# A change to a kernel

A Trainium2 kernel in raw Bass. Each change is traced through the code before it is run; then its result is given, and at the end why.

## The inputs

From the reference program:

~~~python
D_MODEL = 1024
BATCH = 1
SEQ = 256
DEPTH = 1
CHUNK = 64
N_META = 16
HEAD_DIM = 64
Q_BLOCK = 128
POOL_WINDOWS = (2, 4, 8, 16)
N_POOL_GROUPS = 4
POOL_WIDTH = D_MODEL // 4
POOL_GROUP = POOL_WIDTH // N_POOL_GROUPS
FOX_HEADS = (3 * D_MODEL // 8) // HEAD_DIM
FOX_WIDTH = FOX_HEADS * HEAD_DIM
SB_HEADS = (3 * D_MODEL // 8) // HEAD_DIM
SB_WIDTH = SB_HEADS * HEAD_DIM
MIX_WIDTH = POOL_WIDTH + FOX_WIDTH + SB_WIDTH
IN_WIDTH = POOL_WIDTH + 3 * FOX_WIDTH + FOX_HEADS + 3 * SB_WIDTH
IN_SPLITS = (
    POOL_WIDTH,
    POOL_WIDTH + FOX_WIDTH,
    POOL_WIDTH + 2 * FOX_WIDTH,
    POOL_WIDTH + 3 * FOX_WIDTH,
    POOL_WIDTH + 3 * FOX_WIDTH + FOX_HEADS,
    POOL_WIDTH + 3 * FOX_WIDTH + FOX_HEADS + SB_WIDTH,
    POOL_WIDTH + 3 * FOX_WIDTH + FOX_HEADS + 2 * SB_WIDTH,
)
D_FF = ((8 * D_MODEL // 3 + 255) // 256) * 256
EPS = 1e-6
DEPTH_2 = 2
D_FF_2 = 4 * D_MODEL
CONV_CH = D_MODEL // 2
CONV_WIDTH = 31
ATTN_HEAD_DIM = 64
MOBA_BLOCK = 256
def setup_inputs(seed=0):
    out = dict(first_inputs(seed))
    for name, value in second_inputs(seed + 1).items():
        if name != "x":
            out[name + "_2"] = value
    return out
def setup_inputs(seed=0):
    import zlib
    import numpy as np
    out = dict(_drawn_inputs(seed))
    spreads = {}
    factors = {'mix_norm_2': 2.914,
     'ab_ln_g_2': 13.902,
     'ab_ln_b_2': 29.233,
     'c_conv_b_2': 22.279,
     'c_b_r_2': 64.0,
     'c_b_i_2': 28.981,
     'mlp_norm_2': 5.035}
    for name, (base, spread) in spreads.items():
        noise = np.random.default_rng([zlib.crc32(name.encode()), seed]).standard_normal(out[name].shape)
        drawn = base * np.exp(spread * noise) if base else spread * noise
        out[name] = __import__('jax').numpy.asarray(drawn.astype(out[name].dtype))
    for name, factor in factors.items():
        out[name] = (out[name] * factor).astype(out[name].dtype)
    return out
~~~

## The kernel

This version passes the check below. Parts that the changes do not touch are left out, as marked.

~~~python
from contextlib import ExitStack
import concourse.bass as bass
from concourse import mybir
F32 = mybir.dt.float32
F32R = mybir.dt.float32r
ALU = mybir.AluOpType
ACT = mybir.ActivationFunctionType
AX = mybir.AxisListType.X
P = 128
DM = 1024
KC = DM // P
SEQ = 256
NMETA = 16
T1 = NMETA + SEQ
STRIDE_A, PAD_A = 320, 32
# ... lines 16 to 20 left out
HD = 64
QSCALE = HD ** -0.5
# ... lines 23 to 29 left out
CONV_X = SEQ + SHIFTS * (CONV_Q - 1)
LRU_T = 4
LRU_C = 8.0
FF1 = 2816 // P
# ... lines 34 to 39 stand in the diff
IN1 = 0
OUT1 = IN1 + 20
MLP1 = OUT1 + KC
IN2 = MLP1 + 3 * FF1
MLP2 = IN2 + 20 + KC
IN3 = MLP2 + 2 * FF2
OUT3 = IN3 + 16
MLP3 = OUT3 + KC
# ... lines 48 to 63 left out
IN2_FIRST = (0, 4, 2, 6, 1, 5, 3, 7, 8, 12, 16)
# ... lines 65 to 69 left out
CONV_CHUNK = 3
CAT2_STEP = {12: 0, 13: 1, 15: 2, 16: 3, 17: 4, 18: 5}
OUT2_STEP = {13: 0, 14: 1, 16: 2, 17: 3, 18: 4}
# ... lines 73 to 82 stand in the diff
E_MLP1 = E_IN1 + 20
E_IN2 = E_MLP1 + 2 * FF1
E_MLP2 = E_IN2 + 20
E_IN3 = E_MLP2 + FF2
E_MLP3 = E_IN3 + 16
(ACC_OUT1, ACC_MLP1, ACC_OUT2, ACC_MLP2, ACC_OUT3, ACC_MLP3) = range(6)
(A_NORM1, A_MIX1, A_NORM2, A_MIX0, A_CAT2, A_MLP0, A_MIXC, A_LRU, A_MLPC) = range(9)
# ... lines 90 to 97 stand in the diff
       ("c_conv_w_2", LRU_T * KC), ("ab_conv_w_2", CONV_T * CONV_C), ("forget", FOX_HEADS * KC))
COL = {name: sum(n for _, n in PAR[:i]) for i, (name, _) in enumerate(PAR)}
PAR_N = sum(n for _, n in PAR)
# ... lines 101 to 115 left out
def build(nc, slabs, xT, par_in, fbias_in, poolw_in, gatew_in, convw_in, out):
    with ExitStack() as ctx:
        def sb(name, shape, dt=F32):
            return ctx.enter_context(nc.sbuf_tensor(name, shape, dt))
        def sem(name):
            return ctx.enter_context(nc.semaphore(name))
        bank = [ctx.enter_context(nc.psum_tensor(f"bank{i}", [P, 512], F32)) for i in range(8)]
        gemm_bank = bank[0:2]
        acc_bank = bank[2:6]
        stat_bank = bank[6]
        aux_bank = bank[7]
        def half(b, j):
            return b[:, SEQ * (j % 2):SEQ * (j % 2) + SEQ]
        def slot_bank(u):
# ... lines 130 to 135 stand in the diff
        whi = sb("whi", [P, R, KC, P], F32R)
        wlo = sb("wlo", [P, R, KC, P], F32R)
        h = sb("h", [P, KC, T1])
        af = sb("af", [P, KC, SEQ])
        sb("pad_a", [P, PAD_A])
        ahi = sb("ahi", [P, KC * STRIDE_A], F32R)
        alo = sb("alo", [P, KC * STRIDE_A], F32R)
        sq = sb("sq", [P, KC, T1])
        gg, half_gb = sb("gg", [P, KC]), sb("half_gb", [P, 2 * CONV_C])
        std = sb("std", [P, T1])
        rstd = sb("rstd", [P, T1])
        r1, ln_r = sb("r1", [P, SEQ]), sb("ln_r", [P, SEQ])
        proj = sb("proj", [P, 20, T1])
        sb("pad_hid", [P, PAD_A])
        hidhi = sb("hidhi", [P, 4, SEQ], F32R)
        hidlo = sb("hidlo", [P, 4, SEQ], F32R)
# ... lines 152 to 160 left out
        eps2 = sb("eps2", [P, 1])
# ... lines 162 to 176 left out
        hid, hid2 = y[:, 0:2, :], y[:, 2:4, :]
# ... lines 178 to 184 left out
        place = [0]
# ... lines 186 to 204 left out
        raw_loaded = [sem(f"raw_loaded{s}") for s in range(R)]
        piece_loaded = [[sem(f"piece_loaded{b}_{i}") for i in range(PIECES)] for b in range(2)]
        piece_hi, piece_lo = sem("piece_hi"), sem("piece_lo")
        hi_done, lo_done, slab_used = sem("hi_done"), sem("lo_done"), sem("slab_used")
        gemm_evac, acc_ready, prod_ready = sem("gemm_evac"), sem("acc_ready"), sem("prod_ready")
# ... lines 210 to 213 left out
        sq_ready, sum_ready, stat_ready, rstd_ready = sem("sq_ready"), sem("sum_ready"), sem("stat_ready"), sem("rstd_ready")
        plain_sq, plain_sum, plain_stat = sem("plain_sq"), sem("plain_sum"), sem("plain_stat")
        af_ready, ahi_ready, alo_ready = sem("af_ready"), sem("ahi_ready"), sem("alo_ready")
        act_hid, hid_hi, hid_lo = sem("act_hid"), sem("hid_hi"), sem("hid_lo")
# ... lines 218 to 242 left out
        dve_chain, act_chain, pool_chain = sem("dve_chain"), sem("act_chain"), sem("pool_chain")
# ... lines 244 to 252 left out
        def chunk(buf, k, lo=0, in1=False):
            c = STRIDE_A * k + (SHIFTED_IN1 if in1 else SHIFTED).get(k, 0)
            return buf[:, c + lo:c + T1]
        def acc_place(m, j):
# ... lines 257 to 262 stand in the diff
            return chunk(ahi, k, NMETA), chunk(alo, k, NMETA)
        block = ctx.enter_context(nc.Block())
        @block.sync
        def _(sp):
# ... lines 267 to 272 left out
            with sp.Fori(1, NSLABS // R) as it:
                for s in range(R):
                    sp.wait_ge(lo_done, it * R + (s + 1 - R))
                    sp.dma_start(raw[:, s, :, :], slabs[it * R + s]).then_inc(raw_loaded[s], 16)
            for n in range(NSLABS // R * R, NSLABS):
                sp.wait_ge(lo_done, n + 1 - R)
                sp.dma_start(raw[:, n % R, :, :], slabs[n]).then_inc(raw_loaded[n % R], 16)
# ... lines 280 to 284 left out
        def _(pool):
            n = [0]
            def step(ins):
                n[0] += 1
                ins.then_inc(pool_chain, 1)
                pool.wait_ge(pool_chain, n[0])
# ... lines 291 to 293 left out
            def pair_sums(i, lo=NMETA, n=KC // 2):
                for j in range(n):
                    pool.wait_ge(sq_ready, KC * i + 2 * j + 2)
                    a = sq[:, 2 * j, lo:]
                    pool.tensor_tensor(a, a, sq[:, 2 * j + 1, lo:], ALU.add).then_inc(sum_ready, 1)
            def add_chunk(i, a, b, done=None):
                pool.wait_ge(sq_ready, KC * i + b + 1)
                ins = pool.tensor_tensor(sq[:, a, NMETA:], sq[:, a, NMETA:], sq[:, b, NMETA:], ALU.add)
                if done:
                    ins.then_inc(done, 1)
                else:
                    step(ins)
            def six_and_two(i):
                for a, b in ((0, 1), (2, 3), (0, 2), (4, 5)):
# ... lines 308 to 313 stand in the diff
            pool.memset(flg, 0.0).then_inc(fl_zero, 1)
            step(pool.memset(fl_sel, 0.0))
            for i in range(-2, 4):
                ins = pool.affine_select(out=fl_sel, in_=fl_sel, compare_op=ALU.not_equal, fill=1.0, base=-FL_M * i,
# ... lines 318 to 344 left out
            pool.wait_ge(gemm_evac, E_IN1 + 1 + IN1_ORDER.index(PU + 1))
            u_ = proj[:, PU:PU + 2, :]
            step(pool.tensor_tensor(win[:, :, 1:], u_[:, :, 1:], u_[:, :, 0:T1 - 1], ALU.add))
            step(pool.tensor_tensor(win2[:, :, 3:], win[:, :, 3:], win[:, :, 1:T1 - 2], ALU.add))
            step(pool.tensor_tensor(win[:, 1, 7:], win2[:, 1, 7:], win2[:, 1, 3:T1 - 4], ALU.add))
            pool.tensor_tensor(win2[:, 1, 15:], win[:, 1, 15:], win[:, 1, 7:T1 - 8], ALU.add).then_inc(pool_d, 1)
# ... lines 351 to 357 stand in the diff
            pool.tensor_tensor(t8[:, 0, :], t8[:, 0, :], t8[:, 1, :], ALU.add).then_inc(plain_sum, 1)
            for i in range(CONV_C):
# ... lines 360 to 374 left out
            pool.tensor_tensor(sq[:, 4, NMETA:], sq[:, 5, NMETA:], cv[:, 0, :], ALU.add).then_inc(ln_sum, 1)
# ... lines 376 to 378 left out
            step(pool.tensor_tensor(sq[:, 5, NMETA:], sq[:, 6, NMETA:], sq[:, 2, NMETA:], ALU.add))
            pool.wait_ge(ln_sq, 4)
            pool.tensor_tensor(sq[:, 6, NMETA:], sq[:, 5, NMETA:], sq[:, 3, NMETA:], ALU.add).then_inc(ln_sum, 1)
# ... lines 382 to 393 stand in the diff
            add_chunk(N_FINAL, 4, 5, sum_ready)
        @block.scalar
        def _(act):
# ... lines 397 to 404 left out
            def split(n, q=0):
                act.wait_ge(raw_loaded[n % R], 16 * (n // R + (1 if n % R >= 2 else 0) + q))
                if n >= R:
                    act.wait_ge(slab_used, n + R * q - R + 1)
                act.activation(whi[:, n % R, :, :], raw[:, n % R, :, :], ACT.Copy).then_inc(hi_done, 1)
            def split_ahead(n, q=0):
                if n not in EARLY and n + LOOKAHEAD < NSLABS:
                    split(n + LOOKAHEAD, q)
# ... lines 413 to 417 left out
            def residual_squares(i, j):
                if i == N_MIX0:
                    for k in (j, j + 1):
                        act.activation(sq[:, k, NMETA:], h[:, k, NMETA:], ACT.Square, scale=gg[:, k:k + 1]).then_inc(sq_ready, 1)
                else:
                    act.activation(sq[:, j:j + 2, NMETA:], h[:, j:j + 2, NMETA:], ACT.Square).then_inc(sq_ready, 2)
            def residual_hi(i, lo=NMETA):
                for k in range(KC):
                    act.wait_ge(h_ready, KC * (i - 1) + k + 1)
# ... lines 427 to 433 stand in the diff
            def squares(lo=NMETA):
                for k in range(0, KC, 2):
                    act.activation(sq[:, k:k + 2, lo:], h[:, k:k + 2, lo:], ACT.Square).then_inc(sq_ready, 2)
# ... lines 437 to 440 left out
            def inverse_root(dst, tmp, src, n, least=eps):
                link(act.activation(tmp, src, ACT.Ln, bias=least[:, 0:1], scale=1.0 / n))
                return act.activation(dst, tmp, ACT.Exp, scale=-0.5)
            def norm_factor(i, src, lo=NMETA):
                act.wait_ge(stat_ready, i + 1)
                inverse_root(rstd[:, lo:], std[:, lo:], src, DM).then_inc(rstd_ready, 1)
# ... lines 447 to 449 left out
            def values(i, dst, bank):
                act.wait_ge(vT, i + 1)
                act.activation(vtok[:, 0:2, dst:dst + P], bank[:, 0:2 * P].rearrange("p (a b) -> p a b", a=2), ACT.Copy)
                act.activation(vtok[0:NMETA, 2, dst:dst + P], bank[0:NMETA, 2 * P:3 * P], ACT.Copy).then_inc(v_ready, 1)
# ... lines 454 to 482 left out
            for i in range(PIECES):
                act.wait_ge(x_loaded[i], 16)
                for k in (2 * i, 2 * i + 1):
                    g = GAIN[N_NORM1] + k
                    act.activation(chunk(ahi, k, 0, True), h[:, k, :], ACT.Copy, scale=par[:, g:g + 1]).then_inc(ahi_ready, 1)
# ... lines 488 to 514 left out
            for u in range(ROW1_SLOT + KC):
# ... lines 516 to 545 left out
                if u in FOX_STAT:
                    p = FOX_STAT[u]
                    act.wait_ge(hstat, p + 1)
                    inverse_root(sq[:, p, NMETA:], sq[:, p, NMETA:], half(stat_bank, p), HD).then_inc(hstd, 1)
# ... lines 550 to 559 left out
                if u in SB_STAT:
                    p = SB_STAT[u]
                    act.wait_ge(sb_stat, p + 1)
                    inverse_root(sq[:, 3 + p, NMETA:], sq[:, 3 + p, NMETA:], sbs_bank[p], HD).then_inc(sb_std, 1)
# ... lines 564 to 576 left out
            def swiglu(f, n, q=0, row=True):
                split_ahead(n, 3 * q)
                act.wait_ge(gemm_evac, E_MLP1 + 2 * f + 1 + 8 * q)
                act.activation(hid[:, f % 2, :], hidg[:, f % 2, :], ACT.Silu).then_inc(act_hid, 1)
# ... lines 581 to 583 left out
                act.activation(hidhi[:, hid_buf(f, FF1 - 1), :], hid2[:, f % 2, :], ACT.Copy).then_inc(hid_hi, 1)
# ... lines 585 to 594 left out
            swiglu(FF1 - 3, IN2 - 10)
            swiglu(FF1 - 2, IN2 - 7, row=False)
            swiglu(FF1 - 1, IN2 - 5)
            split_ahead(IN2 - 2)
# ... lines 599 to 610 stand in the diff
                    act.activation(sq[:, k, NMETA:], proj[:, 4 + k, NMETA:], ACT.Sigmoid).then_inc(glu, 1)
            exp_ln_tables()
            act.wait_ge(plain_stat, 1)
            act.wait_ge(rstd_ready, RS0[N_MIX0] + 1)
            inverse_root(r1[:, :], std[:, NMETA:], half(stat_bank, 1), DM).then_inc(rstd_ready, 1)
            n = IN2 + len(IN2_FIRST)
            for u in range(MOBA_U + 3):
# ... lines 618 to 621 left out
                if u % 2 == 0:
                    if 1 <= u // 2 <= MOBA_S:
                        transposed(u // 2 - 1, FOX_S, moba_copies)
                    if u == LN_VAR_STEP + 1:
                        act.wait_ge(ln_log, 1)
                        act.activation(ln_r[:, :], std[:, NMETA:], ACT.Exp, scale=-0.5).then_inc(ln_std, 1)
                    if u in PAIR_STEP:
                        pair = PAIR_STEP[u]
                        act.wait_ge(o_ready, FOX_S + 2 * pair + 2)
                        act.activation(af[:, PAIR_CHUNK[pair], :], aux_bank[:, 0:SEQ], ACT.Copy).then_inc(af_ready, 1)
# ... lines 632 to 643 left out
                if u in (1, 3, 5):
                    i = u // 2 + 1
                    act.wait_ge(conv_summed, i)
                    act.activation(cv[:, GLU_ORDER[i], :], half(acc_bank[3], i), ACT.Copy).then_inc(conv, 1)
                if u == LN_MEAN_STEP:
                    for k in range(CONV_C):
                        act.wait_ge(ln_dev, k + 1)
                        act.activation(sq[:, k, NMETA:], cv[:, k, :], ACT.Square).then_inc(ln_sq, 1)
                if u == max(IN2_STEP):
                    act.wait_ge(slab_used, OUT2)
# ... lines 654 to 667 left out
            for i in range(max(CAT2_STEP.values()) + 1, KC):
                if i == KC - 1:
                    act.wait_ge(o_ready, FOX_S + MOBA_S)
                    act.activation(af[:, PAIR_CHUNK[3], :], aux_bank[:, 0:SEQ], ACT.Copy).then_inc(af_ready, 1)
# ... lines 672 to 675 left out
            link(act.activation(lam[:, 0, :], par[:, COL["c_lambda_2"]:COL["c_lambda_2"] + KC], ACT.Abs))
            link(act.activation(lam[:, 1, :], lam[:, 0, :], ACT.Exp, scale=-1.0))
            act.activation(lam[:, 2, :], lam[:, 1, :], ACT.Ln, bias=1.0).then_inc(lam_ln, 1)
# ... lines 679 to 700 stand in the diff
                split_ahead(base + 2 * FF2 - 2)
            squared_relu_mlp(MLP2, E_MLP2)
            residual_hi(N_MIXC)
            split_early(IN3)
            norm_factor(N_MIXC, stat_bank[:, 0:SEQ])
            def gates(k):
                act.wait_ge(lru_sum, k + 1)
                for g, (dst, name) in enumerate(((sq[:, k, NMETA:], "c_b_r_2"), (y[:, k, :], "c_b_i_2"))):
                    b = COL[name] + k
                    act.activation(dst, half(acc_bank[k % 4], g), ACT.Sigmoid, bias=par[:, b:b + 1]).then_inc(lru_gate, 1)
# ... lines 711 to 713 left out
                act.activation(t8[:, k, :], sq[:, k, NMETA:], ACT.Tanh, scale=lam[:, 0, k:k + 1]).then_inc(lru_tanh, 1)
            def gelus(j0, j1):
                act.wait_ge(gemm_evac, E_IN3 + KC + j1)
                act.activation(proj[:, j0:j1, NMETA:], proj[:, j0:j1, NMETA:], ACT.Gelu_apprx_tanh).then_inc(lru_gelu, j1 - j0)
            for i in range(2 * KC):
                if IN3 + i < OUT3 - 1:
                    split_ahead(IN3 + i)
                if i < KC:
                    w, b = COL["c_conv_w_2"] + KC * (LRU_T - 1) + i, COL["c_conv_b_2"] + i
                    act.wait_ge(gemm_evac, E_IN3 + i + 1)
# ... lines 724 to 741 left out
            for j in range(KC):
                if j == 2:
                    act.wait_ge(slab_used, OUT3)
# ... lines 745 to 748 left out
                    gelus(6, KC)
            split_ahead(MLP3 - 1)
# ... lines 751 to 757 stand in the diff
                g = GAIN[N_FINAL] + k
                act.activation(af[:, k, :], h[:, k, NMETA:], ACT.Copy, scale=par[:, g:g + 1]).then_inc(scaled, 1)
            norm_factor(N_FINAL, half(aux_bank, 0))
        @block.vector
        def _(dve):
# ... lines 763 to 767 left out
            def split(n, q=0):
                dve.wait_ge(hi_done, n + 1 + R * q)
                dve.tensor_tensor(wlo[:, n % R, :, :], raw[:, n % R, :, :], whi[:, n % R, :, :].bitcast(F32),
                                  ALU.subtract).then_inc(lo_done, 1)
            def split_ahead(n, q=0):
                if n not in EARLY_LO and n + LOOKAHEAD < NSLABS:
                    split(n + LOOKAHEAD, q)
# ... lines 775 to 778 left out
            def operand_lo(s, k):
                dve.wait_ge(ahi_ready, KC * s + k + 1)
                hi, lo = row_operand(s, k)
                dve.tensor_tensor(lo, af[:, k, :], hi.bitcast(F32), ALU.subtract).then_inc(alo_ready, 1)
# ... lines 783 to 789 left out
            def acc_add(m, n, i, s):
                for j in range(KC):
# ... lines 792 to 795 left out
                    else:
                        dve.wait_ge(slab_used, n + 1)
                    dve.tensor_tensor(h[:, j, NMETA:], acc_place(m, j), h[:, j, NMETA:], ALU.add)\
                       .then_inc(h_ready, 1)
# ... lines 800 to 808 stand in the diff
            def maxima(s, s0, keys, biased):
                n = keys[s % 2]
# ... lines 811 to 844 left out
            for i in range(PIECES):
                for b in range(2):
# ... lines 847 to 851 left out
                    dve.tensor_tensor(wlo[w], raw[w], whi[w].bitcast(F32), ALU.subtract)\
                       .then_inc(lo_done if i == PIECES - 1 else piece_lo, 1)
                for k in (2 * i, 2 * i + 1):
                    residual_lo(N_NORM1, A_NORM1, k, 0)
            def quad_sum(j):
                dve.wait_ge(sum_ready, 2 * j + 2)
                a = sq[:, 4 * j, :]
                dve.tensor_tensor(a, a, sq[:, 4 * j + 2, :], ALU.add).then_inc(quad_ready, 1)
            split(2)
            dve.wait_ge(fl_parts, 1)
            dve.tensor_scalar(fl_part, acc_bank[1][:, 0:T1], 1.0, None, ALU.mult).then_inc(fl_copied, 1)
# ... lines 863 to 892 left out
            for u in range(ROW1_SLOT + KC):
# ... lines 894 to 928 left out
                if u == 7:
                    dve.wait_ge(pool_mixed, 1)
                    for c in range(2):
                        g = COL["pool_scale"] + c
                        dve.tensor_scalar(af[:, c, :], half(aux_bank, c), par[:, g:g + 1], None, ALU.mult).then_inc(af_ready, 1)
# ... lines 934 to 951 left out
            dve.wait_ge(rstd_ready, RS0[N_NORM2] + 1)
            def swiglu(f, n, q=0, row=True):
                dve.wait_ge(slab_used, n + 1 + 12 * q)
                src = aux_bank if f == 1 else gemm_bank[0]
                dve.tensor_tensor(hidg[:, f % 2, :], src[:, NMETA:T1], rstd[:, NMETA:], ALU.mult).then_inc(gemm_evac, 1)
                split_ahead(n, 3 * q)
                dve.wait_ge(slab_used, n + 2 + 12 * q)
                dve.tensor_tensor(hidu[:, f % 2, :], gemm_bank[1][:, NMETA:T1], rstd[:, NMETA:], ALU.mult).then_inc(gemm_evac, 1)
                dve.wait_ge(gemm_evac, E_MLP1 + 2 * f + 2 + 8 * q)
                dve.wait_ge(act_hid, f + 1 + 4 * q)
                dve.tensor_tensor(hid2[:, f % 2, :], hidu[:, f % 2, :], hid[:, f % 2, :], ALU.mult).then_inc(prod_ready, 1)
                if f == FF1 - 1:
                    split_ahead(n + 1, 3 * q)
                dve.wait_ge(hid_hi, f + 1 + 4 * q)
# ... lines 966 to 977 left out
            swiglu(FF1 - 4, IN2 - 13)
            swiglu(FF1 - 3, IN2 - 10)
            swiglu(FF1 - 2, IN2 - 7, row=False)
            swiglu(FF1 - 1, IN2 - 5)
# ... lines 982 to 987 stand in the diff
                    dve.wait_ge(rstd_ready, RS0[N_MIX0] + 2)
                g = COL["final_norm"] + k
                dve.scalar_tensor_tensor(h[:, k, NMETA:], h[:, k, NMETA:], par[:, g:g + 1], r1[:, :],
                                         ALU.mult, ALU.mult).then_inc(h_final, 1)
# ... lines 992 to 997 stand in the diff
                    z = zpad[:, k, t:t + SEQ]
                    if t == 0:
                        link(dve.tensor_scalar(cv[:, k, :], z, par[:, w:w + 1], None, ALU.mult))
                    elif t < CONV_T - 1:
                        link(dve.scalar_tensor_tensor(cv[:, k, :], z, par[:, w:w + 1], cv[:, k, :], ALU.mult, ALU.add))
                    else:
                        dve.scalar_tensor_tensor(cv[:, k, :], z, par[:, w:w + 1], cv[:, k, :], ALU.mult, ALU.add)\
                           .then_inc(conv_taps, 1)
# ... lines 1006 to 1012 stand in the diff
                slope = 2.0 ** (-8.0 * (2 * (s // 2) + hd + 1) / MOBA_HEADS)
                return dve.scalar_tensor_tensor(dst, dist[:, t, 0:n], -slope, gemm_bank[hd][:, 0:n],
                                                ALU.mult, ALU.add)
            n = IN2 + len(IN2_FIRST)
            for u in range(MOBA_U + 3):
# ... lines 1018 to 1041 left out
                if u in SILU_STEP:
                    dve.wait_ge(af_ready, KC * F_CAT2 + 3)
                    for k in SILU_STEP[u]:
                        dve.wait_ge(ln_half, k + 1)
                        c = af[:, CONV_CHUNK + k, :]
                        dve.scalar_tensor_tensor(c, sq[:, k, NMETA:], 1.0, c, ALU.add, ALU.mult).then_inc(af_ready, 1)
                if u == LN_MEAN_STEP:
                    dve.wait_ge(ln_mean, 1)
                    dve.wait_ge(conv_taps, 1)
                    for k in range(CONV_C):
                        dve.scalar_tensor_tensor(cv[:, k, :], half(acc_bank[3], 0), -1.0 / (CONV_C * P), cv[:, k, :],
                                                 ALU.mult, ALU.add).then_inc(ln_dev, 1)
# ... lines 1054 to 1056 left out
                split_ahead(OUT2 + i)
                for k in RESIDUAL_ROW[i]:
                    final_residual(k)
# ... lines 1060 to 1087 stand in the diff
                split_ahead(base + 2 * FF2 - 2)
            squared_relu_mlp(MLP2, E_MLP2, FF1)
            link(dve.memset(proj[:, 8:16, NMETA - LRU_T + 1:NMETA], 0.0))
# ... lines 1091 to 1098 left out
            dve.wait_ge(rstd_ready, RS0[N_MIXC] + 1)
            def decay_steps(js):
                for j in js:
                    dve.wait_ge(lru_exp, j + 1)
                    dve.wait_ge(lru_ix, j + 1)
                    dve.scalar_tensor_tensor(y[:, j, :], proj[:, 8 + j, NMETA:], 1.0, y[:, j, :], ALU.add, ALU.mult).then_inc(lru_y, 1)
# ... lines 1105 to 1109 left out
            def gated_output(j):
                dve.wait_ge(lru_gelu, j + 1)
                dve.tensor_tensor(af[:, j, :], t8[:, j, :], proj[:, j, NMETA:], ALU.mult).then_inc(af_ready, 1)
# ... lines 1113 to 1145 left out
                    gated_output(j + 1)
                split_ahead(OUT3 + j - 2)
            split_ahead(MLP3 - 2)
# ... lines 1149 to 1154 stand in the diff
            dve.wait_ge(h_ready, KC * (ACC_MLP3 + 1))
            for k in range(FINAL_D):
                g = GAIN[N_FINAL] + k
                ins = dve.tensor_scalar(af[:, k, :], h[:, k, NMETA:], par[:, g:g + 1], None, ALU.mult)
            link(ins)
            dve.wait_ge(rstd_ready, RS0[N_FINAL] + 1)
# ... lines 1161 to 1166 left out
        def _(pe):
            def three(dst, n, j, xh, xl, start=False, stop=False):
                hi, lo = whi[:, n % R, j, :], wlo[:, n % R, j, :]
                pe.matmul(dst, hi, xh, start=start, stop=False, skip_group_check=True)
                pe.matmul(dst, hi, xl, start=False, stop=False, skip_group_check=True)
# ... lines 1172 to 1199 stand in the diff
                    first_high(n, s, k)
                for k in range(KC):
# ... lines 1202 to 1224 left out
            def row(n, xh, xl, q=0, first=False, last=False, m=None):
                slab_ready(n, q)
                for j in range(KC):
                    own = m == ACC_MLP3 and j == KC - 1
                    ins = three(acc_place(m, j), n, j, xh, xl, start=first and (j % 2 == 0 or own), stop=last)
                    if last and j % 2 and j < KC - 1:
                        ins.then_inc(acc_ready, 1)
                ins.then_inc(slab_used, 1)
# ... lines 1233 to 1241 stand in the diff
                for j in range(KC):
                    dst = acc_place(acc, j)
                    three(dst, n, j, hidhi[:, f % 2, :], hidlo[:, f % 2, :])
                    ins = three(dst, n + 1, j, hidhi[:, 2, :], hidlo[:, 2, :], stop=True)
                    if j % 2 and j < KC - 1 or acc == ACC_MLP3 and j == KC - 2:
# ... lines 1247 to 1253 stand in the diff
                            pe.wait_ge(sum_ready, SUM0[i] + k // 4 + 1)
                        else:
                            pe.wait_ge(sq_ready, KC * i + k + 1)
                        ins = pe.matmul(half(aux_bank, 0), ones[:, :], sq[:, k, lo:], start=(k == 0), stop=(k == 7))
                    ins.then_inc(stat_ready, 1)
                    return
                for j, k in enumerate(SUMS[i]):
                    pe.wait_ge(sum_ready, SUM0[i] + j + 1)
                    ins = pe.matmul(dst, ones[:, :], sq[:, k, lo:], start=(j == 0), stop=(j == len(SUMS[i]) - 1))
                ins.then_inc(stat_ready, 1)
            def first_stats():
# ... lines 1265 to 1267 left out
                ins.then_inc(stat_ready, 1)
            def plain_stats():
                pe.wait_ge(plain_sum, 1)
                pe.matmul(half(stat_bank, 1), ones[:, :], t8[:, 0, :], start=True, stop=True).then_inc(plain_stat, 1)
# ... lines 1272 to 1366 left out
            def sb_sums(p):
                pe.wait_ge(sb_ones, 2)
                pe.wait_ge(sb_lo, p + 1)
                first, second = sum_bank
# ... lines 1371 to 1396 left out
            for u in range(ROW1_SLOT + KC):
# ... lines 1398 to 1434 left out
                if u in FOX_STAT:
                    p = FOX_STAT[u]
                    pe.wait_ge(hsq, p + 1)
                    pe.matmul(half(stat_bank, p), block64[:, :], sq[:, p, NMETA:], start=True, stop=True).then_inc(hstat, 1)
                if u in SB_STAT:
# ... lines 1440 to 1443 left out
                    pe.matmul(sbs_bank[p], block64[:, :], sq[:, 3 + p, NMETA:], start=True, stop=True).then_inc(sb_stat, 1)
                if u in SB_SCORES:
                    p = SB_SCORES[u]
                    pe.wait_ge(gemm_evac, E_IN1 + 1 + IN1_ORDER.index((KS + 1, KS + 2, QS + 2)[p]))
# ... lines 1448 to 1450 left out
                if 1 <= u < ROW1_SLOT:
# ... lines 1452 to 1454 left out
                    pe.wait_ge(gemm_evac, E_IN1 + n - IN1 - 1)
                    column(n, slot_bank(u), lo=in1_lo(IN1_ORDER[n - IN1]), in1=True)
                if u >= ROW1_SLOT:
                    if u == ROW1_SLOT:
                        pe.wait_ge(v_ready, 6)
                        pe.wait_ge(gemm_evac, E_IN1 + 20)
                    operand_row(OUT1, A_MIX1, u - ROW1_SLOT)
            def gate_up(f, n, q=0):
                if f > 1:
                    pe.wait_ge(gemm_evac, E_MLP1 + 2 * f - 1 + 8 * q)
                column(n, aux_bank if f == 1 else gemm_bank[0], 3 * q)
                pe.wait_ge(gemm_evac, E_MLP1 + 2 * f + 8 * q)
# ... lines 1467 to 1478 left out
            hidden_row(FF1 - 4, IN2 - 8, FF1 - 4)
            gate_up(FF1 - 2, IN2 - 7)
            gate_up(FF1 - 1, IN2 - 5)
# ... lines 1482 to 1492 stand in the diff
            def moba_bank(pair):
                pe.wait_ge(v_ready, 7 + pair)
                if pair >= 1:
# ... lines 1496 to 1510 left out
            for u in range(MOBA_U + 3):
# ... lines 1512 to 1514 left out
                if new_pair:
                    pe.wait_ge(gemm_evac, taken - (1 if u else 0))
                s = u // 2
                if u % 2 == 0:
                    if s < MOBA_S:
                        pair_scores(s, FOX_S, 8, 12, NMETA, MOBA_N, gemm_bank)
                    if s == 1:
                        pe.wait_ge(rstd_ready, RS0[N_MIX0] + 2)
# ... lines 1523 to 1529 left out
                if new_pair:
                    pe.wait_ge(gemm_evac, taken)
# ... lines 1532 to 1535 left out
                if u in IN2_STEP:
                    pe.wait_ge(gemm_evac, taken - 1)
# ... lines 1538 to 1547 left out
                if u == LN_MEAN_STEP:
                    pe.wait_ge(ln_sum, 1)
                    pe.matmul(half(acc_bank[3], 0), ones[:, :], sq[:, 4, NMETA:], start=True, stop=True).then_inc(ln_mean, 1)
                if u == LN_VAR_STEP:
                    pe.wait_ge(ln_sum, 2)
                    pe.matmul(half(acc_bank[3], 1), ones[:, :], sq[:, 6, NMETA:], start=True, stop=True).then_inc(ln_var, 1)
            for i in range(max(OUT2_STEP.values()) + 1, KC):
# ... lines 1555 to 1571 stand in the diff
                    column(base + FF2 - 3 + f, gemm_bank[f % 2])
                hidden_row(FF2 - 3, base + 2 * FF2 - 3, m0 + FF2 - 3, acc=acc)
                last_rows(FF2 - 2, base + 2 * FF2 - 2, m0 + FF2 - 2, acc)
# ... lines 1575 to 1577 left out
            for i in range(2, 2 * KC):
                if i > 2:
                    pe.wait_ge(gemm_evac, E_IN3 + i - 1)
# ... lines 1581 to 1595 left out
def lay_out(a, np):
    def column(w, c0):
        return w[:, c0:c0 + P].reshape(KC, P, P).transpose(1, 0, 2).reshape(P, DM)
    def columns(w, order):
        return [column(w, P * c) for c in order]
    def rows(w, order=None):
# ... lines 1602 to 1614 left out
    s += behind(list(zip(columns(a["w_gate"][0], range(FF1)), columns(a["w_up"][0], range(FF1)))), rows(a["w_down"][0]))
    s += columns(a["ab_w_in_2"][0], IN2_FIRST + tuple(IN2_STEP.values()))
    s += rows(a["ab_w_out_2"][0], OUT2_ORDER)
# ... lines 1618 to 1625 stand in the diff
    s += columns(a["c_w_in_2"][0], IN3_ORDER)
    s += rows(a["c_w_out_2"][0])
    s += mlp[1]
# ... lines 1629 to 1653 left out
~~~

## The check

Each version is built for the chip and then run in the instruction-level simulator with its race detector on. The run must end, and the outputs must be finite and agree with the reference within bounds. A version can fail by a data race, a semaphore race, a deadlock, NaN or inf, wrong values, a read of memory that it has not written, or a refusal by the build. The simulator fills memory that was never written with NaN and refuses most reads of bytes that still belong to an earlier tile.

## Change 1, to the kernel above

~~~diff
--- before.py
+++ after.py
@@ -34,6 +34,7 @@
 FF2 = 4096 // P
 R = 4
 LOOKAHEAD = R - 1
+FIRST_SPLITS = {1: (4,), 2: (5, 6), 3: (7,), 4: (8,)}
 FINAL_D = 5
 WARM_UP, WARM_UP_2 = 10, 5
 PIECES = KC // 2
@@ -73,10 +74,11 @@
 OUT2_ORDER = (4, 5, 6, 0, 1, 2, 3, 7)
 PAIR_STEP = {6: 0, 10: 1, 14: 2}
 LN_MEAN_STEP, LN_VAR_STEP, LN_NORM_STEP, SILU_STEP = 9, 11, 13, {15: (0, 1), 17: (2, 3)}
-PLAIN_COLUMN = 4
+PLAIN_COLUMN = 6
 RESIDUAL_ROW = {5: (0, 1, 2), 6: (3, 4, 5), 7: (6, 7)}
 DVE_SPLITS = {13: (-1,), 14: (0,), 15: (1,), 16: (2,), 17: (3,), 18: (4,)}
 SQUARES_ROWS, SQUARES_CHUNKS = {1: (0,), 3: (2,), 7: (4, 6)}, {1: (0,), 3: (2,), 5: (4,), 7: (6,)}
+SQUARES_LAST = {7: (0, 2, 4, 6)}
 GATES = {k + 3: (k,) for k in range(6)} | {9: (6, 7)}
 IN3_ORDER = tuple(range(8, 16)) + tuple(range(8))
 E_IN1 = 0
@@ -90,8 +92,10 @@
 (F_MIX1, F_CAT2, F_CONV, F_LRU) = range(4)
 (N_NORM1, N_NORM2, N_MIX0, N_MLP0, N_MIXC, N_MLPC, N_FINAL) = range(7)
 RS0 = (0, 1, 2, 4, 5, 6, 7)
-SUMS = ((0, 2, 4, 6), (0, 2, 4, 6), (0, 6), (0, 2, 4, 6), (0, 6), (0, 2, 4, 6))
-SUM0 = (0, 4, 8, 10, 14, 16, 20)
+SUMS = ((0, 2, 4, 6), (0, 2, 4, 6), (0,), (0,), (0, 6), (0,))
+SUM0 = (0, 4, 8, 9, 10, 12, 13)
+LATE = {N_MIX0: IN2, N_MLP0: MLP2, N_MLPC: MLP3}
+LATE_COLUMNS = 5
 PAR = (("norm1", KC), ("norm2", KC), ("final_norm", KC), ("mix_norm_2", 2 * KC), ("mlp_norm_2", 2 * KC),
        ("final_norm_2", KC), ("c_conv_b_2", KC), ("c_b_r_2", KC), ("c_b_i_2", KC), ("c_lambda_2", KC),
        ("pool_scale", 2), ("fox_out_gain", 3), ("sb_out_gain", 3), ("ab_ln_g_2", CONV_C), ("ab_ln_b_2", CONV_C),
@@ -130,6 +134,15 @@
             return acc_bank[3] if u % 2 else gemm_bank[0]
         def col_bank(i):
             return aux_bank if i == 2 else gemm_bank[i % 2]
+        def late_place(i):
+            if i < LATE_COLUMNS:
+                return (half(stat_bank, 0), gemm_bank[0][:, NMETA:T1], gemm_bank[1][:, NMETA:T1], half(aux_bank, 0),
+                        half(aux_bank, 1))[i]
+            return gemm_bank[i % 2][:, NMETA:T1]
+        def first_place(s, b, lo):
+            return late_place(b) if s in (A_MIX0, A_MLP0, A_MLPC) else gemm_bank[b][:, lo:T1]
+        def stat_place(i):
+            return half(stat_bank, 1 if i in LATE else 0)
         def in1_bank(i):
             return acc_bank[0] if i == 3 else col_bank(i)
         raw = sb("raw", [P, R, KC, P])
@@ -257,6 +270,8 @@
             return half(stat_bank, 1) if m == ACC_MLP3 and j == KC - 1 else half(acc_bank[j // 2], j)
         def hid_buf(f, last):
             return 2 if f == last else f % 2
+        def relu_buf(f):
+            return f if f < LATE_COLUMNS - 1 else hid_buf(f, FF2 - 1)
         def row_operand(s, k):
             if s == A_LRU and k < 2:
                 return hidhi[:, k, :], hidlo[:, k, :]
@@ -308,6 +323,16 @@
                     add_chunk(i, a, b)
                 add_chunk(i, 0, 4, sum_ready)
                 add_chunk(i, 6, 7, sum_ready)
+            def all_sum(i):
+                pool.wait_ge(lo_done, LATE[i] + 3)
+                for a in (0, 2, 4, 6):
+                    pool.wait_ge(sq_ready, KC * i + a + 2)
+                    n[0] += 1
+                    pool.tensor_tensor(sq[:, a, NMETA:], sq[:, a, NMETA:], sq[:, a + 1, NMETA:], ALU.add).then_inc(pool_chain, 1)
+                pool.wait_ge(pool_chain, n[0])
+                add_chunk(i, 0, 2)
+                add_chunk(i, 4, 6)
+                add_chunk(i, 0, 4, sum_ready)
             pool.memset(ones[:, :], 1.0).then_inc(consts, 1)
             pool.memset(eps[:, :], EPS).then_inc(consts, 1)
             pool.memset(eps2[:, :], EPS * EPS).then_inc(consts, 1)
@@ -351,7 +376,7 @@
             pair_sums(N_NORM2)
             for k in range(CONV_C):
                 pool.dma_start(convw[:, k, :, :, :], convw_in[:, k, :, :, :]).then_inc(convw_loaded, 16)
-            six_and_two(N_MIX0)
+            all_sum(N_MIX0)
             for j in range(2, KC, 2):
                 pool.wait_ge(plain_sq, j + 2)
                 step(pool.tensor_tensor(t8[:, 0:2, :], t8[:, 0:2, :], t8[:, j:j + 2, :], ALU.add))
@@ -382,12 +407,12 @@
             pool.wait_ge(o_ready, FOX_S + MOBA_S)
             for g in range(2):
                 pool.dma_start(gatew[:, g, :, :], gatew_in[g]).then_inc(gatew_loaded, 16)
-            pair_sums(N_MLP0)
+            all_sum(N_MLP0)
             six_and_two(N_MIXC)
             for j in range(KC):
                 pool.wait_ge(lru_gate, 2 * j + 2)
                 pool.tensor_tensor(y[:, j, :], y[:, j, :], af[:, j, :], ALU.mult).then_inc(lru_ix, 1)
-            pair_sums(N_MLPC)
+            all_sum(N_MLPC)
             for a, b in ((0, 1), (2, 3)):
                 add_chunk(N_FINAL, a, b)
             add_chunk(N_FINAL, 0, 2, sum_ready)
@@ -427,7 +452,8 @@
                     if i < N_FINAL:
                         g = GAIN[i] + k
                         act.activation(chunk(ahi, k, lo), h[:, k, lo:], ACT.Copy, scale=par[:, g:g + 1]).then_inc(ahi_ready, 1)
-                        for j in (SQUARES_CHUNKS if i in (N_MIX0, N_MIXC) else SQUARES_ROWS).get(k, ()):
+                        order = SQUARES_CHUNKS if i in (N_MIX0, N_MIXC) else SQUARES_LAST if i in LATE else SQUARES_ROWS
+                        for j in order.get(k, ()):
                             residual_squares(i, j)
                     else:
                         act.activation(sq[:, k, lo:], h[:, k, lo:], ACT.Square).then_inc(sq_ready, 1)
@@ -599,12 +625,15 @@
             exp_ln_tables()
             residual_hi(N_MIX0)
             split_early(IN2)
-            act.wait_ge(stat_ready, N_MIX0 + 1)
-            inverse_root(rstd[:, NMETA:], std[:, NMETA:], half(stat_bank, 0), DM, eps2).then_inc(rstd_ready, 1)
+            split_ahead(IN2 + 2)
+            split_ahead(IN2 + 3)
             for k in range(0, KC, 2):
                 act.activation(t8[:, k:k + 2, :], h[:, k:k + 2, NMETA:], ACT.Square).then_inc(plain_sq, 2)
+            act.wait_ge(stat_ready, N_MIX0 + 1)
+            inverse_root(rstd[:, NMETA:], std[:, NMETA:], stat_place(N_MIX0), DM, eps2).then_inc(rstd_ready, 1)
             for i in range(len(IN2_FIRST)):
-                split_ahead(IN2 + i)
+                if i not in (2, 3):
+                    split_ahead(IN2 + i)
                 if i in (1, 3, 5, 7):
                     k = GLU_ORDER[i // 2]
                     act.wait_ge(gemm_evac, E_IN2 + i + 1)
@@ -679,22 +708,24 @@
             split_ahead(OUT2 + KC - 1)
             residual_hi(N_MLP0)
             split_early(MLP2)
-            norm_factor(N_MLP0, stat_bank[:, 0:SEQ])
+            split_ahead(MLP2 + 2)
+            split_ahead(MLP2 + 3)
+            norm_factor(N_MLP0, stat_place(N_MLP0))
             def squared_relu(f, n, e0, q=0, row=True):
-                split_ahead(n, q)
+                if f >= LATE_COLUMNS:
+                    split_ahead(n, q)
                 act.wait_ge(gemm_evac, e0 + f + 1 + 2 * q)
-                if f == 2:
-                    act.wait_ge(slab_used, n + 2)
-                act.activation(hidhi[:, hid_buf(f, FF2 - 1), :], hid[:, f % 2, :], ACT.Square).then_inc(hid_hi, 1)
-                if f >= 2 and row:
+                act.activation(hidhi[:, relu_buf(f), :], hid[:, f % 2, :], ACT.Square).then_inc(hid_hi, 1)
+                if f >= LATE_COLUMNS and row:
                     split_ahead(n + 1, q)
             def squared_relu_mlp(base, e0):
-                for f in range(3):
+                for f in range(LATE_COLUMNS):
                     squared_relu(f, base + f, e0)
-                split_ahead(base + 4)
-                with act.Fori(0, (FF2 - 5) // 2) as it:
+                    for n in FIRST_SPLITS.get(f, ()):
+                        split_ahead(base + n)
+                with act.Fori(0, (FF2 - 7) // 2) as it:
                     for j in range(2):
-                        squared_relu(3 + j, base + 5 + 2 * j, e0, it)
+                        squared_relu(LATE_COLUMNS + j, base + 9 + 2 * j, e0, it)
                 squared_relu(FF2 - 3, base + 2 * FF2 - 7, e0)
                 squared_relu(FF2 - 2, base + 2 * FF2 - 5, e0, row=False)
                 squared_relu(FF2 - 1, base + 2 * FF2 - 4, e0)
@@ -751,7 +782,9 @@
             exp_ln_tables()
             residual_hi(N_MLPC)
             split_early(MLP3)
-            norm_factor(N_MLPC, stat_bank[:, 0:SEQ])
+            split_ahead(MLP3 + 2)
+            split_ahead(MLP3 + 3)
+            norm_factor(N_MLPC, stat_place(N_MLPC))
             squared_relu_mlp(MLP3, E_MLP3)
             residual_hi(N_FINAL)
             for k in range(FINAL_D, KC):
@@ -800,9 +833,9 @@
                 if s is not None:
                     for j in range(KC):
                         residual_lo(i, s, j)
-            def take(n, src, d, scale=1.0, lo=NMETA, ahead=True):
+            def take(n, src, d, scale=1.0, lo=NMETA, ahead=True, place=None):
                 dve.wait_ge(slab_used, n + 1)
-                dve.scalar_tensor_tensor(proj[:, d, lo:], src[:, lo:T1], scale, rstd[:, lo:],
+                dve.scalar_tensor_tensor(proj[:, d, lo:], src[:, lo:T1] if place is None else place, scale, rstd[:, lo:],
                                          ALU.mult, ALU.mult).then_inc(gemm_evac, 1)
                 if ahead:
                     split_ahead(n)
@@ -982,6 +1015,8 @@
             split_ahead(IN2 - 2)
             acc_add(ACC_MLP1, IN2 - 1, N_MIX0, A_MIX0)
             split_early(IN2)
+            for i in range(1, 4):
+                split_ahead(IN2 + i)
             dve.wait_ge(rstd_ready, RS0[N_MIX0] + 1)
             def final_residual(k):
                 if k == 0:
@@ -992,6 +1027,7 @@
             def taps(t0, n):
                 k = GLU_ORDER[0]
                 if n and t0 == 0:
+                    dve.wait_ge(plain_stat, 1)
                     dve.wait_ge(z_pad, 1)
                 for t in range(t0, t0 + n):
                     w = COL["ab_conv_w_2"] + CONV_C * t + k
@@ -1006,7 +1042,9 @@
                 return t0 + n
             tap = 0
             for i, c in enumerate(IN2_FIRST):
-                take(IN2 + i, col_bank(i), c, QSCALE if 8 <= c < 12 else 1.0)
+                if i == 3:
+                    dve.wait_ge(slab_used, IN2 + LATE_COLUMNS)
+                take(IN2 + i, None, c, QSCALE if 8 <= c < 12 else 1.0, ahead=i > 3, place=late_place(i))
                 tap = taps(tap, TAPS_COLUMN.get(i, 0))
             def alibi_bias(s, hd, dst):
                 t, n = s % 2, MOBA_N[s % 2]
@@ -1060,28 +1098,32 @@
             dve.wait_ge(h_final, KC)
             acc_add(ACC_OUT2, MLP2 - 1, N_MLP0, A_MLP0)
             split_early(MLP2)
+            for i in range(1, 4):
+                split_ahead(MLP2 + i)
             dve.wait_ge(rstd_ready, RS0[N_MLP0] + 1)
             def squared_relu(f, n, e0, m0, q=0, row=True):
-                dve.wait_ge(slab_used, n + 1 + 4 * q)
-                dve.scalar_tensor_tensor(hid[:, f % 2, :], col_bank(f)[:, NMETA:T1], 0.0, rstd[:, NMETA:],
+                dve.wait_ge(slab_used, n + 1 + 4 * q + (1 if f == 3 else 0))
+                dve.scalar_tensor_tensor(hid[:, f % 2, :], late_place(f), 0.0, rstd[:, NMETA:],
                                          ALU.max, ALU.mult).then_inc(gemm_evac, 1)
-                split_ahead(n, q)
+                if f >= LATE_COLUMNS:
+                    split_ahead(n, q)
                 dve.wait_ge(gemm_evac, e0 + f + 1 + 2 * q)
                 dve.tensor_tensor(hid2[:, f % 2, :], hid[:, f % 2, :], hid[:, f % 2, :], ALU.mult).then_inc(prod_ready, 1)
                 dve.wait_ge(prod_ready, m0 + f + 1 + 2 * q)
                 dve.wait_ge(hid_hi, m0 + f + 1 + 2 * q)
-                b = hid_buf(f, FF2 - 1)
+                b = relu_buf(f)
                 dve.tensor_tensor(hidlo[:, b, :], hid2[:, f % 2, :], hidhi[:, b, :].bitcast(F32),
                                   ALU.subtract).then_inc(hid_lo, 1)
-                if f >= 2 and row:
+                if f >= LATE_COLUMNS and row:
                     split_ahead(n + 1, q)
             def squared_relu_mlp(base, e0, m0):
-                for f in range(3):
+                for f in range(LATE_COLUMNS):
                     squared_relu(f, base + f, e0, m0)
-                split_ahead(base + 4)
-                with dve.Fori(0, (FF2 - 5) // 2) as it:
+                    for n in FIRST_SPLITS.get(f, ()):
+                        split_ahead(base + n)
+                with dve.Fori(0, (FF2 - 7) // 2) as it:
                     for j in range(2):
-                        squared_relu(3 + j, base + 5 + 2 * j, e0, m0, it)
+                        squared_relu(LATE_COLUMNS + j, base + 9 + 2 * j, e0, m0, it)
                 squared_relu(FF2 - 3, base + 2 * FF2 - 7, e0, m0)
                 squared_relu(FF2 - 2, base + 2 * FF2 - 5, e0, m0, row=False)
                 squared_relu(FF2 - 1, base + 2 * FF2 - 4, e0, m0)
@@ -1149,6 +1191,8 @@
             split_ahead(MLP3 - 1)
             acc_add(ACC_OUT3, MLP3 - 1, N_MLPC, A_MLPC)
             split_early(MLP3)
+            for i in range(1, 4):
+                split_ahead(MLP3 + i)
             dve.wait_ge(rstd_ready, RS0[N_MLPC] + 1)
             squared_relu_mlp(MLP3, E_MLP3, FF1 + FF2)
             acc_add(ACC_MLP3, NSLABS - 1, N_FINAL, None)
@@ -1172,28 +1216,31 @@
                 return pe.matmul(dst, lo, xh, start=False, stop=stop, skip_group_check=True)
             def slab_ready(n, q=0):
                 pe.wait_ge(lo_done, n + 1 + R * q)
-            def column(n, bank, q=0, lo=NMETA, amid=None, in1=False):
+            def column(n, bank, q=0, lo=NMETA, amid=None, in1=False, place=None, at=3):
                 slab_ready(n, q)
                 for k in range(KC):
-                    if amid and k == 3:
+                    if amid and k == at:
                         amid()
-                    ins = three(bank[:, lo:T1], n, k, chunk(ahi, k, lo, in1), chunk(alo, k, lo, in1), k == 0, k == KC - 1)
+                    ins = three(bank[:, lo:T1] if place is None else place, n, k, chunk(ahi, k, lo, in1), chunk(alo, k, lo, in1), k == 0, k == KC - 1)
                 ins.then_inc(slab_used, 1)
             def first_high(n, s, k, lo=NMETA):
                 pe.wait_ge(ahi_ready, KC * s + k + 1)
                 for b in range(2):
-                    dst, slot = gemm_bank[b][:, lo:T1], (n + b) % R
+                    dst, slot = first_place(s, b, lo), (n + b) % R
                     for w in (whi, wlo):
                         pe.matmul(dst, w[:, slot, k, :], chunk(ahi, k, lo, s == A_NORM1), start=(k == 0 and w is whi), stop=False,
                                   skip_group_check=True)
             def first_low(n, s, k, lo=NMETA):
                 pe.wait_ge(alo_ready, KC * s + k + 1)
                 for b in range(2):
-                    dst, slot = gemm_bank[b][:, lo:T1], (n + b) % R
+                    dst, slot = first_place(s, b, lo), (n + b) % R
                     ins = pe.matmul(dst, whi[:, slot, k, :], chunk(alo, k, lo, s == A_NORM1), start=False, stop=(k == KC - 1),
                                     skip_group_check=True)
                     if k == KC - 1:
                         ins.then_inc(slab_used, 1)
+            def late_columns(n, i):
+                for c in range(2, LATE_COLUMNS):
+                    column(n + c, None, place=late_place(c), amid=(lambda: stats(i)) if c == LATE_COLUMNS - 1 else None, at=1)
             def first_columns(n, s):
                 slab_ready(n + 1)
                 for k in range(KC):
@@ -1233,9 +1280,10 @@
             def operand_row(n0, s, i):
                 pe.wait_ge(alo_ready, KC * s + i + 1)
                 row(n0 + i, *row_operand(s, i), first=(i == 0), last=(i == KC - 1))
-            def hidden_row(f, n, m, q=0, first=False, acc=None):
+            def hidden_row(f, n, m, q=0, first=False, acc=None, buf=None):
+                b = f % 2 if buf is None else buf
                 pe.wait_ge(hid_lo, m + 1)
-                row(n, hidhi[:, f % 2, :], hidlo[:, f % 2, :], q, first, m=acc)
+                row(n, hidhi[:, b, :], hidlo[:, b, :], q, first, m=acc)
             def last_rows(f, n, m, acc=None):
                 pe.wait_ge(hid_lo, m + 2)
                 slab_ready(n + 1)
@@ -1247,7 +1295,7 @@
                         ins.then_inc(acc_ready, 1)
                 ins.then_inc(slab_used, 2)
             def stats(i, lo=NMETA):
-                dst = half(stat_bank, 0) if lo else stat_bank[:, 0:T1]
+                dst = stat_place(i) if lo else stat_bank[:, 0:T1]
                 if i == N_FINAL:
                     for k in (0, 6, 4, 7):
                         if k < 6:
@@ -1482,11 +1530,10 @@
             hidden_row(FF1 - 3, IN2 - 3, FF1 - 3)
             last_rows(FF1 - 2, IN2 - 2, FF1 - 2)
             first_columns(IN2, A_MIX0)
-            stats(N_MIX0)
-            for i in range(2, len(IN2_FIRST)):
-                if i > 2:
-                    pe.wait_ge(gemm_evac, E_IN2 + i - 1)
-                column(IN2 + i, col_bank(i))
+            late_columns(IN2, N_MIX0)
+            for i in range(LATE_COLUMNS, len(IN2_FIRST)):
+                pe.wait_ge(gemm_evac, E_IN2 + (3 if i < 7 else i - 1))
+                column(IN2 + i, None, place=late_place(i))
                 if i == PLAIN_COLUMN:
                     plain_stats()
             n, taken = IN2 + len(IN2_FIRST), E_IN2 + len(IN2_FIRST)
@@ -1555,17 +1602,16 @@
                 operand_row(OUT2, A_CAT2, i)
             def squared_relu_mlp(base, e0, m0, s, i, acc):
                 first_columns(base, s)
-                stats(i)
-                column(base + 2, col_bank(2))
-                hidden_row(0, base + 3, m0, first=True, acc=acc)
-                hidden_row(1, base + 4, m0 + 1, acc=acc)
+                late_columns(base, i)
+                for f in range(LATE_COLUMNS - 1):
+                    hidden_row(f, base + LATE_COLUMNS + f, m0 + f, first=(f == 0), acc=acc, buf=relu_buf(f))
                 def column_and_row(f, n, q=0):
                     pe.wait_ge(gemm_evac, q * 2 + (e0 + f - 1))
                     column(n, gemm_bank[f % 2], q)
                     hidden_row(f - 1, n + 1, q * 2 + (m0 + f - 1), q, acc=acc)
-                with pe.Fori(0, (FF2 - 5) // 2) as it:
+                with pe.Fori(0, (FF2 - 7) // 2) as it:
                     for j in range(2):
-                        column_and_row(3 + j, base + 5 + 2 * j, it)
+                        column_and_row(LATE_COLUMNS + j, base + 9 + 2 * j, it)
                 column_and_row(FF2 - 3, base + 2 * FF2 - 7)
                 for f in (FF2 - 2, FF2 - 1):
                     pe.wait_ge(gemm_evac, e0 + f - 1)
@@ -1618,8 +1664,8 @@
     mlp = []
     for i in range(2):
         ups, downs = columns(a["w_up_2"][i], range(FF2)), rows(a["w_down_2"][i])
-        mlp.append(ups[0:3] + downs[0:2])
-        for u, d in zip(ups[3:], downs[2:]):
+        mlp.append(ups[0:LATE_COLUMNS] + downs[0:LATE_COLUMNS - 1])
+        for u, d in zip(ups[LATE_COLUMNS:], downs[LATE_COLUMNS - 1:]):
             mlp[i] += [u, d]
         mlp[i] = mlp[i][:-3] + [ups[-1]] + downs[-3:]
     s += mlp[0]
~~~

### Trace

1. The hunks, in order.
 - Constants: `FIRST_SPLITS`, `PLAIN_COLUMN` 4→6, `SQUARES_LAST`, shorter `SUMS`/`SUM0`, `LATE`, `LATE_COLUMNS = 5`.
 - `late_place`, `first_place`, `stat_place`: columns 0..4 go to stat_bank half 0, gemm_bank 0, gemm_bank 1, and aux halves 0 and 1; the statistic goes to stat_bank half 1.
 - `relu_buf`: hidhi/hidlo buffers 0..3 for f<4, then `hid_buf`.
 - Pool: `all_sum` waits `lo_done` and reduces sq to chunk 0, with one `sum_ready`.
 - Scalar: squares after chunk 7; early splits of base+2 and base+3; new MLP schedule; plain squares moved before the norm factor.
 - Vector: `take` with a place, three early splits, `plain_stat` wait, f==3 and i==3 waits on `slab_used`.
 - PE: `late_columns` with stats amid the last late column, `hidden_row` with buf, loop of (FF2-7)//2.
 - Layout: 5 ups, 4 downs, then pairs.

2. Slab layout, FF2 = 32. The list starts with 5+4 = 9 slabs; pairs follow for ups[5..31], downs[4..30]: 27 pairs, then `downs` is exhausted of [31]? `downs[4:]` has 28 entries, so zip stops at 27, ending (up31, down30). `[:-3]` drops (down29, up31, down30), then adds up31, down29, down30, down31. Total 9+54-3+4 = 64 = 2·FF2. Column f≥5 sits at 9+2(f-5); f=5 at 9, f=28 at 55. `FF2-3`=29 at 57 = 2·32-7. f=30 at 59 = 2·32-5; up31 at 60 = 2·32-4. Row f-1 follows each column at n+1: row 4 at 10. `hidden_row(FF2-3, base+61)` and last rows 62, 63 agree. Loop trips: (32-7)//2 = 12 trips of 2 give f = 5..28, then 29, 30, 31. Consistent.

3. Split schedule, `LOOKAHEAD` = 3. Old scheme: base, base+1 early, then `split_ahead(n)` splits n+3. Scalar now: `split_early(base)` (left out), `split_ahead(base+2)`, `(base+3)` give base+5, base+6. Vector: `split_ahead(base+1..3)` give base+4..6. The scalar's split of base+4 must then come from split_early or an earlier split; previously the first `split_ahead(base)` after early gave base+3, unless EARLY holds base. With `split_ahead(base+1)` giving base+4, the scalar set looks short by one compared with vector, but EARLY and EARLY_LO are separate names and left out. The old vector called split_ahead on f=0,1,2 (base..base+2) and base+4, with base+3 never named; then loop f=3 names base+5, base+6. So old vector called base, base+1, base+2, base+4, base+5... yet base+6 must be split: base+3 belongs to row 0, which has `f>=2 and row`: at f=2, n+1 = base+3. So all base..base+4 were named, in order. For scalar the same. So EARLY must contain base (and base+1 for scalar) for split_early to do work already; scalar's new list names base+2, base+3, and vector's base+1, base+2, base+3. That fits EARLY = base, base+1 and EARLY_LO = base.

4. The IN2 hunk tests that reading: scalar now names IN2+2 and IN2+3, then `if i not in (2, 3)` still names IN2+0, IN2+1, IN2+4. For i=0,1 order would be wrong unless both are in EARLY, so the skip supports it. Vector `ahead=i > 3` leaves 4 onward, with 1..3 named before, so 0 is in EARLY_LO. In the MLP, after f=0: none; `FIRST_SPLITS` f=1 names 4, f=2 names 5,6, f=3 names 7, f=4 names 8; then f=5 names 9 and 10. Splits of base+7..base+11 are all covered in order.

5. Do the early splits deadlock? Scalar split base+6 waits `slab_used` ≥ base+3: slot reuse needs column 2 done. Column 2's own wait is on `lo_done` base+3 only. Scalar then goes to `norm_factor`, needing stats, which PE issues in column 4 at k=1. Column 4 needs lo_done base+5: vector split(base+4), needing hi_done base+5 and slab base used. Slabs base, base+1 are counted in `first_low` without rstd. Vector split base+6 waits on the scalar's hi of base+6, which needs slab_used base+3; fine. Pool `all_sum` waits `lo_done` ≥ base+3, which is reached before. No cycle.

6. MLP steady split waits: after f=1, split base+7 needs slab_used base+4 (column 3). f=2 splits base+8 (needs base+5, column 4) and base+9 (slot 1, slab base+5 = row 0, needs base+6 used). f=2 on scalar: base+8, base+9 after f=2's Square. Row 0 needs hid_lo m0+1, done at vector f=0. Closed. f=3: split base+10 needs row 1 at base+6 used, hid_lo from f=1: done. f=4: base+11 needs row 2 at base+7 used. f=5 names 9 → base+12, needs base+9 used: column 5? Base+8 is row 3 and base+9 is column 5. Split base+12 needs used base+8+1 = row 3, hid_lo f=3: done. On vector f=5 waits slab_used base+10 first, fine; then split_ahead(n) base+12. Scalar f=5 splits base+12 before Square. f=5 n+1 = base+13 needs used base+10, column 5. Closed.

7. hid buffer reuse. `hidhi[relu_buf]`: f=0→0, 1→1, 2→2, 3→3, f=4→0, f=5→1, f=6→0, ..., f=31→2. The removed line is `if f == 2: act.wait_ge(slab_used, n + 2)`. f=4 overwrites buffer 0, read by row 0 at base+5. Which line orders it on scalar? Scalar at f=3: `split_ahead(base+7)` waits on raw and slab_used (base+10)-4+1 = base+7, i.e. rows 0 (base+5) and 1 (base+6) done. Before f=4's Square that has happened. So buffer 0 free. f=5 overwrites buffer 1, row 1 (base+6): closed too. f=6 writes buffer 0 = row 4's read at base+10. f=6 n = base+11: `split_ahead(base+11)` splits base+14, waits slab_used base+11, that is base+10 done. Closed. f=31→2, row 2 long past. Vector's hidlo write waits hid_hi of the same f, inheriting this.

8. PE row order in the loop: `column_and_row(5)` waits gemm_evac e0+4: column 5 writes gemm_bank[1], last held late column 2, evacuated by count 3. e0+4 ≥ that. f=6 uses gemm_bank[0], held column 1; fine. Index parity: vector reads late_place(f) with f≥5 gives gemm_bank[f%2], matching `gemm_bank[f % 2]`. In the loop it reads f = 5 or 6, alternating, as does `hid[:, f % 2]`.

9. PSUM bank sharing. Is a reader on another engine in a bank that PE writes? stat_bank: half 0 is column 0, half 1 the statistic. Vector reads column 0 only after `rstd_ready`, hence after stats. The statistic's start clears the has_written bits of the bank, but column 0's group is finished by then. Scalar reads half 1 while PE writes aux half 1 and others. Vector reads stat half 0 after the scalar finished. Aux halves: column 3 in half 0, column 4 in half 1. Vector reads column 3 with the extra wait: slab_used base+5 = column 4 done (n+1 = base+4, +1). Closed. Column 4's start clears bits after column 3 ended. Column 0's and 1's interleaved groups are in separate banks.

10. Could stats' start matmul sit in the middle of column 4 harm it? Different banks (stat, aux). IN2: after column 4, column 5 waits E_IN2+3: gemm_bank[1] was column 2, count 3. Column 6 writes gemm_bank[0], column 1, count 3 covers it. i=7 waits count 6: column 5 taken. Column 6 then calls plain_stats: stat_bank half 1, start. Vector's read of stat half 0 was take 0, done by count 3; scalar's rstd read is done before that. Scalar's read of half 1 as plain follows `plain_stat`. Closed. Old `plain_stats` waits `plain_sum`, Pool after plain_sq, moved earlier on scalar. Good.

11. The plain squares write t8 before the stat wait. Who last used t8? The FOX part and any earlier users lie in omitted lines; before, t8 was written after `stat_ready` N_MIX0, a wait implying PE finished MLP1. Now scalar has waited `h_ready` for all chunks in residual_hi, which follows the acc adds on vector. An equivalent or nearly equivalent order. Vector's `plain_stat` wait before taps guards cv or zpad against t8 storage, suggesting an alias; the taps first run at whatever TAPS_COLUMN says. Is there a cycle? Vector waits plain_stat inside taps(tap) after some column i; PE issues plain_stats after column 6, which needs evac count 3. Column 6 needs lo_done IN2+7. Vector's take(3) has no split; take(4) splits IN2+7. If TAPS_COLUMN's first i is under 4, a cycle would arise: column 6 needs vector's IN2+7 split, held behind the wait. TAPS_COLUMN is left out; with z_pad and GLU order, the first taps need chunk GLU_ORDER[0]'s gate from scalar, which itself follows i = 1 or later. If the first tap column is 4 or later, column 6 has only splits IN2+4..7 to meet. Column 6 is slab IN2+6, needing lo_done IN2+7, which is split(IN2+6), named at IN2+3, before the takes.

12. Step 11's slab count is corrected by its last sentence: `slab_ready(n)` waits n+1, so column 6 is satisfied by the early splits. Column 5 likewise. Thus no cycle for any tap column i≥2 (count 3 needed from takes 0..2). Scalar plain squares precede its waits. The z_pad wait existed already.

13. Pool `all_sum`: four adds issued without waits between, disjoint chunks, then a wait for all four counts; `add_chunk(0,2)`, `(4,6)` step. `add_chunk` waits sq_ready KC*i+b+1, already met. sum_ready per LATE is 1: SUM0 = 0,4,8,9,10,12,13 matches totals 4,4,1,1,2,1. For N_FINAL base 13 consistent. sq_ready counts stay 8 per norm. `plain_sq` ordering is separate.

14. Pool's sq writes versus earlier readers: the scalar squares come after chunk 7's `h_ready`; N_MIX0 writes two singles for each j, covered by 0,2,4,6. Late squares let vector/PE earlier readers finish. `lo_done` wait: Is a semaphore clear involved? None.

15. acc_bank: row 0 start with `first`, evacuated by acc_add earlier. ACC_MLP3's chunk 7 is `half(stat_bank, 1)`; `own` issues start there at row 0. start clears the bank's bits, and half 1 also held the MLPC statistic. The scalar reads that before rstd_ready; row 0 waits hid_lo after it, and column 0 in half 0 has been evacuated for f=0 before hid_lo m0+1. Closed. MLP3's last stats use aux half 0 for N_FINAL, with columns 3, 4 long gone. For OUT2/MLP2, aux_bank's earlier users: column 3 writes aux half 0 after first columns; prior reads were in af copies for pair 3, which precede `ahi_ready` chains. gates use acc banks. stat_bank half 0 for column 0 in first_high: earlier readers of stat_bank were, among others, norm factors and the plain root, all long before.

16. For MLP1→IN2, aux_bank held swiglu f==1, read early. gemm banks 0 and 1 of swiglu's last columns are read before hid_lo of FF1-1, which last_rows waits on. For OUT2, gemm_bank and aux readers finish before the last row's operands. At MLP2, column 1 in gemm_bank[0] likewise. hidhi buffers 2 and 3 at MLP3: `row_operand(A_LRU)` uses hidhi 0,1 for OUT3, finished before h_ready. Shape [P,4,SEQ] holds index 3; aliases of hidhi are not visible.

17. Forecast: counts, slots, banks and waits line up. The riskiest access is the f=4 Square into hidhi buffer 0 after the removed slab wait, closed by scalar's `split_ahead(base + 7)` waiting `slab_used` at base+7. Residual risk lies in t8 and tap aliases in lines left out. A pass is expected.

Verdict before the run: it passes the check (chance of passing: 72 in 100).

### Result

The version passed the check. It also gave the right result on a Trainium2 chip.

## Why change 1 passed

A near version failed with a data race:

~~~text
PsumBankConflict: PSUM bank conflict (core 0): DVE READ(bank6) and the earlier PE WRITE(bank6) both use PSUM bank 6, partitions 0-31, and nothing orders them: the earlier instruction is PE instruction #5607 and engine DVE is only synchronized with PE instructions through #5583.
Prior Instruction I-7569 :  PE Matmult out=[dt.float32@bank6_set+256:[[512, 128], [1, 256]]] in=[dt.float32r@hidhi_set+256:[[1024, 128], [1, 256]], dt.float32r@wlo_set+896:[[4096, 128], [1, 128]]] start_tensor_calc=False stop_tensor_calc=False tile_size=(128, 128) tile_position=(0, 0)  update:S[slab_used]++1
[cut]
~~~

From that version to this one (the hunks that bear on the fault; 3 others are left out):

~~~diff
--- before.py
+++ after.py
@@ -137,7 +137,9 @@
         def late_place(i):
             if i < LATE_COLUMNS:
-                return (gemm_bank[0][:, NMETA:T1], gemm_bank[1][:, NMETA:T1], half(aux_bank, 0), half(stat_bank, 0),
+                return (half(stat_bank, 0), gemm_bank[0][:, NMETA:T1], gemm_bank[1][:, NMETA:T1], half(aux_bank, 0),
                         half(aux_bank, 1))[i]
             return gemm_bank[i % 2][:, NMETA:T1]
+        def first_place(s, b, lo):
+            return late_place(b) if s in (A_MIX0, A_MLP0, A_MLPC) else gemm_bank[b][:, lo:T1]
         def stat_place(i):
             return half(stat_bank, 1 if i in LATE else 0)
@@ -1225,5 +1227,5 @@
                 pe.wait_ge(ahi_ready, KC * s + k + 1)
                 for b in range(2):
-                    dst, slot = gemm_bank[b][:, lo:T1], (n + b) % R
+                    dst, slot = first_place(s, b, lo), (n + b) % R
                     for w in (whi, wlo):
                         pe.matmul(dst, w[:, slot, k, :], chunk(ahi, k, lo, s == A_NORM1), start=(k == 0 and w is whi), stop=False,
@@ -1232,5 +1234,5 @@
                 pe.wait_ge(alo_ready, KC * s + k + 1)
                 for b in range(2):
-                    dst, slot = gemm_bank[b][:, lo:T1], (n + b) % R
+                    dst, slot = first_place(s, b, lo), (n + b) % R
                     ins = pe.matmul(dst, whi[:, slot, k, :], chunk(alo, k, lo, s == A_NORM1), start=False, stop=(k == KC - 1),
                                     skip_group_check=True)
~~~

In MLP3 the accumulator for chunk 7 is `half(stat_bank, 1)`, so every hidden row writes bank 6. Bank 6 also holds a late column, and Vector's read of that column must be ordered with every row, here by coming before any row starts.

Here that column is column 0: `late_place(0)` is `half(stat_bank, 0)`, and `first_place` makes the first columns write there. Vector reads it at f = 0, before it increments `hid_lo`. Row 0 cannot start until `pe.wait_ge(hid_lo, m + 1)` sees that count, so no row overlaps the read.

The near version had column 3 in `half(stat_bank, 0)`, read only at f = 3. Its PE instruction writes `bank6_set+256` from `hidhi_set+256`, buffer 1, and increments `slab_used`: row 1's last matmul. A row is 8 × 3 = 24 matmuls, and 5607 − 5583 = 24, so Vector was ordered through row 0 only. That fits the split of base+9 after f = 2, whose high half waits for `slab_used` at base+6. The message does not name the Vector line; likely it is the f = 3 read.

The deciding rule, that two engines must not use one bank and partition quadrant unordered, comes from the message. The Trainium skill's PSUM page agrees, includes disjoint columns of one bank, and reports hardware errors for such pairs.

The trace in hindsight. Step 15 decided it: it saw that `ACC_MLP3`'s chunk 7 shares stat_bank and that column 0 is read before `hid_lo m0+1`.

Step 14 is false for one of the three `LATE` norms: "The scalar squares come after chunk 7's `h_ready`". `N_MIX0` takes `SQUARES_CHUNKS`, so its squares follow chunks 1, 3, 5 and 7. Step 1's "squares after chunk 7" has the same error.

Step 3 says "base+3 never named", then corrects it: the old f = 2 row split named it. Step 11's "column 6 needs vector's IN2+7 split" is false: it needs slab IN2+6, as step 12 found.

Step 13's "four adds issued without waits between" is false as written: `pool.wait_ge(sq_ready, KC * i + a + 2)` stands before each add, and only the `pool_chain` wait is put off to the end. Step 6's "slot 1" holds only when counted from base: both MLP bases, 122 and 210, leave 2 modulo `R`, so slab base+9 sits in slot 3. Step 15's list of earlier stat_bank readers omits the `FOX_STAT` roots, which read `half(stat_bank, p)` during IN1 and OUT1, and also the `FOX_COPY` copies and `moba_copies`.

Steps 3, 4, 11 and 16 rested on left-out lines (the early sets, any earlier users of t8, `TAPS_COLUMN`, buffer aliases). The pass settles those doubts for the simulator; the chip run gave the right result.

To carry over. When columns are spread over PSUM banks that also hold an accumulator or statistic, check for each bank that the other engine's reads are ordered with every write to any half of it, including accumulator chunks placed there in only one of the phases.
